# A change to a kernel

A Trainium2 kernel in raw Bass. Each change is traced through the code before it is run; then its result is given, and at the end why.

## The inputs

From the reference program:

~~~python
D_MODEL = 1024
BATCH = 1
SEQ = 256
DEPTH = 2
N_MIXERS = 2
HEAD_DIM = 64
N_HEADS = D_MODEL // HEAD_DIM
N_KV = 4
GQA = N_HEADS // N_KV
ROT_DIM = HEAD_DIM // 4
ROPE_THETA = 500000.0
NORM_EPS = 1e-6
Q_W = N_HEADS * HEAD_DIM
KV_W = N_KV * HEAD_DIM
CMP_LEN = 32
CMP_STRIDE = 16
CMP_HID = 4 * HEAD_DIM
SEL_BLOCK = 64
SEL_COUNT = 8
WINDOW = 256
NSA_Q_BLOCK = 32
NSA_IN = 2 * Q_W + 6 * KV_W + 3 * N_HEADS
MOBA_BLOCK = 256
MOBA_TOPK = 3
MOBA_Q_BLOCK = 8
MOBA_IN = 2 * Q_W + 2 * KV_W
N_A = (DEPTH + 1) // 2
N_B = DEPTH // 2
DEPTH_2 = 1
N_HEADS_A = 8
N_KV_A = 2
GROUP_A = N_HEADS_A // N_KV_A
N_HEADS_B = 8
WINDOW_2 = 128
WIN_BLOCK = 128
T5_BUCKETS = 32
T5_MAX_DIST = 128
GRID_W = 64
NA_ROWS = 8
NA_COLS = 16
PEER_HEADS = 8
PEER_KEYS = 128
N_EXPERTS = PEER_KEYS * PEER_KEYS
PEER_QDIM = 256
PEER_HALF = PEER_QDIM // 2
PEER_TOPK = 16
PEER_CHUNK = 128
EPS = 1e-6
NEG = -1e30
W_QA = N_HEADS_A * HEAD_DIM
W_KVA = N_KV_A * HEAD_DIM
W_B = N_HEADS_B * HEAD_DIM
def setup_inputs(seed=0):
    out = dict(first_inputs(seed))
    for name, value in second_inputs(seed + 1).items():
        if name != "x":
            out[name + "_2"] = value
    return out
def setup_inputs(seed=0):
    import zlib
    import numpy as np
    out = dict(_drawn_inputs(seed))
    spreads = {}
    factors = {'norm_g': 6.432,
     'ada_b': 2.982,
     'nsa_q_norm': 8.0,
     'nsa_k_norm': 8.0,
     'nsa_cmp_pe': 3.628,
     'nsa_cmp_b1': 8.0,
     'nsa_gate_b': 5.795,
     'moba_q_norm': 8.0,
     'moba_k_norm': 8.0,
     'norm1_g_2': 21.429,
     'sink_a_2': 8.0,
     'out_norm_a_2': 44.288,
     'out_norm_b_2': 36.448,
     'final_g_2': 8.618,
     'b_ada_2': 4.033,
     't5_table_2': 8.0,
     'rpb_b_2': 8.0,
     'norm2_g_2': 8.0,
     'w_query_2': 4.751,
     'sub_keys_2': 4.713,
     'u_experts_2': 5.243,
     'v_experts_2': 4.731}
    for name, (base, spread) in spreads.items():
        noise = np.random.default_rng([zlib.crc32(name.encode()), seed]).standard_normal(out[name].shape)
        drawn = base * np.exp(spread * noise) if base else spread * noise
        out[name] = __import__('jax').numpy.asarray(drawn.astype(out[name].dtype))
    for name, factor in factors.items():
        out[name] = (out[name] * factor).astype(out[name].dtype)
    return out
~~~

## The kernel

This version passes the check below. Parts that the changes do not touch are left out, as marked.

~~~python
from contextlib import ExitStack
import numpy as np
import concourse.bass as bass
from concourse import mybir
F32 = mybir.dt.float32
F32R = mybir.dt.float32r
I32 = mybir.dt.int32
U32 = mybir.dt.uint32
ALU = mybir.AluOpType
ACT = mybir.ActivationFunctionType
AX = mybir.AxisListType.X
P = 128
S = 256
NT = S // P
D = 1024
DC = D // P
HD = 64
NH = 16
NKV = 4
GQA = NH // NKV
ROT = HD // 4
HALF = ROT // 2
THETA = 500000.0
EPS = 1e-6
CMP_LEN, CMP_STRIDE = 32, 16
NCMP = (S - CMP_LEN) // CMP_STRIDE + 1
CPAD = 32
CMP_HID = 4 * HD
NPAIR = CMP_LEN * HD // P
NEG = -1e30
FLOOR = -1e29
# ... lines 32 to 39 stand in the diff
BLK = 4
COLS = [("c", 8), ("c_2", 8), ("norm_g", 16), ("ada_b", 48), ("b_ada_2", 48), ("norm1_g_2", 8), ("norm2_g_2", 8),
        ("out_norm_a_2", 4), ("out_norm_b_2", 4), ("nsa_cmp_b1", 4)]
ROWS = [("nsa_q_norm", HD), ("nsa_k_norm", 3 * HD), ("moba_q_norm", HD), ("moba_k_norm", HD), ("nsa_gate_b", 3 * NH),
        ("sink_a_2", HA)]
def offsets(table):
    at, out = 0, {}
    for name, n in table:
        out[name] = (at, at + n)
        at += n
    return out, at
COL_AT, NCOL = offsets(COLS)
ROW_AT, NROW = offsets(ROWS)
class Line:
    def __init__(self, nc, stack, eng, name):
        self.eng, self.sem, self.count, self.seen = eng, stack.enter_context(nc.semaphore(name)), 0, {}
        self.name = name
    def need(self, *marks):
        for m in marks:
            if m is not None and self.seen.get(m[0].name, 0) < m[1]:
                self.eng.wait_ge(m[0], m[1])
                self.seen[m[0].name] = m[1]
    def did(self, inst):
        self.count += 1
        inst.then_inc(self.sem, 1)
        return (self.sem, self.count)
    def last(self):
        return (self.sem, self.count) if self.count else None
class Load:
    def __init__(self, nc, stack, name):
        self.sem, self.n = stack.enter_context(nc.semaphore(name)), 0
    def did(self, inst):
        self.n += 16
        inst.then_inc(self.sem, 16)
        return (self.sem, self.n)
class Bank:
    def __init__(self, tensor):
        self.t, self.free = tensor, None
# ... lines 78 to 80 left out
def build(nc, st, a, dbg):
    V, A, G, T, Y = (Line(nc, st, e, n) for e, n in (
        (nc.vector, "vec"), (nc.scalar, "act"), (nc.gpsimd, "pool"), (nc.tensor, "pe"), (nc.sync, "sp")))
    ve, ac, po, pe, sy = nc.vector, nc.scalar, nc.gpsimd, nc.tensor, nc.sync
    def sb(name, shape, dt=F32):
        return st.enter_context(nc.sbuf_tensor(name, shape, dt))
    arena = sb("arena", [P, ARENA])
    top = [0]
    def carve(shape, stack, dt=F32):
        n = int(np.prod(shape[1:]))
        at = top[0]
        top[0] = at + n
        assert top[0] <= ARENA, (top[0], ARENA)
        stack.callback(top.__setitem__, 0, at)
        view = arena[0:shape[0], at:at + n]
        if dt != F32:
            view = view.bitcast(dt)
        names = "abcd"[:len(shape) - 1]
        if len(shape) == 2:
            return view
        return view.rearrange(f"p ({' '.join(names)}) -> p {' '.join(names)}", **dict(zip(names, shape[1:])))
    stores = []
    def load(dst, src, name, eng=None):
        return Load(nc, st, name).did((eng or sy).dma_start(dst, src))
    def meet(with_loads=False):
        marks = [e.last() for e in (V, A, G, T)]
        for e in (V, A, G, T) if not with_loads else (V, A, G, T, Y):
            e.need(*[m for m in marks if m is not None])
    banks = [Bank(st.enter_context(nc.psum_tensor(f"bank{i}", [P, 512], F32))) for i in range(8)]
    turn = {"proj": 0, "spare": 0}
    spare_pair = [2]
    def proj_bank():
        b = banks[turn["proj"] % 2]
        turn["proj"] += 1
        return b
    def spare_bank():
        b = banks[spare_pair[0] + turn["spare"] % 2]
        turn["spare"] += 1
        return b
    later = []
    def run_later():
        due = later[:]
        later.clear()
        for work in due:
            work()
# ... lines 126 to 129 left out
    causal = sb("causal", [P, S])
    cmp_mask = sb("cmp_mask", [P, NT, CPAD])
    iota_k = sb("iota_k", [P, P])
# ... lines 133 to 137 left out
    gate_row = [sb(f"gate_row{i}", [P, D]) for i in range(2)]
# ... lines 139 to 142 left out
    hkT = sb("hkT", [P, 3, S])
    layers = ExitStack()
    st.callback(layers.close)
    raw_all = sb("raw", [P, 4, D])
    ring = [raw_all[:].rearrange("p a n -> p (a n)")] + [carve([P, DC * WT], layers) for i in range(RING - 1)]
    hT = carve([P, DC, S], layers)
# ... lines 149 to 154 left out
    m_cols = load(cols[:], a["cols"], "ld_cols")
    m_pos = load(pos_i[:], a["pos"], "ld_pos", ac)
# ... lines 157 to 243 left out
    def ask_chunks():
        while chunk_count["asked"] < min(len(chunk_order), chunk_count["used"] + CHUNKS):
            i, (l, j, c) = chunk_count["asked"] % CHUNKS, chunk_order[chunk_count["asked"]]
            src = a["ada_w"][l] if l < 2 else a["w_ada_2"]
# ... lines 248 to 250 left out
    def ada_steps(layer, j):
# ... lines 252 to 256 left out
        if j % 6 >= 4:
            side = j % 2
# ... lines 259 to 266 left out
        if whole:
            w, m_w, slot = stream(a["ada_w"][layer][:, j * WT:(j + 1) * WT], DC, WT)
        for c in range(DC):
            yield
            if whole:
                V.need(m_w)
                src = w[:, c, :]
            else:
# ... lines 275 to 277 left out
                src = chunk_buf[i]
# ... lines 279 to 357 left out
    def scaled_columns(t, factor, shift=None):
        def put(half, bank, m_t):
            e = A if half else V
            e.need(m_t)
            for i in range(4):
                c = 4 * half + i
                dst, src = hT[:, c, t * P:(t + 1) * P], bank[:, i * P:(i + 1) * P]
                add = None if shift is None else shift[:, c:c + 1]
# ... lines 366 to 397 left out
    def project(src, width, use, tile=None):
        w, m_w, slot = tile or stream(src, DC, width)
# ... lines 400 to 409 left out
    def project_cols(src, width, use, tile=None):
        if h_mark[NT - 1] is None:
            run_later()
        w, m_w, slot = tile or stream(src, DC, width)
        for i in range(width // P):
            b = proj_bank()
            T.need(b.free, m_w, *[m for ms in h_mark for m in ms])
            for c in range(DC):
                last = pe.matmul(b.t[:, 0:S], w[:, c, i * P:(i + 1) * P], hT[:, c, :], start=c == 0, stop=c == DC - 1)
            slot_free[slot] = m = T.did(last)
            run_later()
            b.free = use(i, b.t[:, 0:S], m)
            trickle(3)
    hn = sb("head_ms", [P, NH])
    def head_norm(src, dst, n, g, tab, post, tmp, marks, g_heads=None):
        s3, d3, t3 = (v.rearrange("p (h d) -> p h d", d=HD) for v in (src, dst, tmp))
# ... lines 426 to 441 left out
        s_lo = sind[0:np_, tab, 0:HALF].unsqueeze(1).broadcast_to([np_, n, HALF])
        s_hi = sind[0:np_, tab, HALF:ROT].unsqueeze(1).broadcast_to([np_, n, HALF])
# ... lines 444 to 448 left out
    def q_tile_use(qT, j, tab_g, bufs):
        def use(t, ps, m):
            qn, tmp = bufs[t]
            m_src, mq = head_norm(ps, qn[:], 8, tab_g, t, HD ** -0.5, tmp[:], [m])
            def turn_over():
                b = spare_bank()
                T.need(b.free, mq, m_ident)
                for i in range(4):
                    last = pe.transpose(b.t[:, i * P:(i + 1) * P], qn[:, i * P:(i + 1) * P], ident[:])
                A.need(T.did(last))
                b.free = A.did(ac.activation(qT[:, 4 * j:4 * j + 4, t * P:(t + 1) * P],
                                             b.t[:].rearrange("p (i n) -> p i n", i=4), ACT.Copy))
            later.append(turn_over)
            return m_src
        return use
    def kv_tile_use(kT, v_sb, g, bufs):
        def use(t, ps, m):
            kn, tmp = bufs[t]
            dup = kn[:, 2 * P:4 * P + 2 * P]
            m_src, mk = head_norm(ps[:, 0:NKV * HD], kn[:, 0:NKV * HD], NKV, g, t, 1.0, tmp[:, 0:NKV * HD], [m])
            A.need(m_src)
            m_v = A.did(ac.activation(v_sb[:, t, :], ps[:, NKV * HD:2 * NKV * HD], ACT.Copy))
            G.need(mk)
            mk = G.did(po.tensor_copy(dup.rearrange("p (g u d) -> p g u d", g=NKV, u=2),
                                      kn[:, 0:NKV * HD].rearrange("p (g d) -> p g d", g=NKV).unsqueeze(2).broadcast_to(
                                          [P, NKV, 2, HD])))
            def turn_over():
                b = spare_bank()
                T.need(b.free, mk, m_ident)
                for i in range(NKV):
                    last = pe.transpose(b.t[:, i * P:(i + 1) * P], dup[:, i * P:(i + 1) * P], ident[:])
                A.need(T.did(last))
                b.free = A.did(ac.activation(kT[:, :, t * P:(t + 1) * P], b.t[:].rearrange("p (i n) -> p i n", i=NKV),
                                             ACT.Copy))
            later.append(turn_over)
            return m_v
# ... lines 485 to 498 left out
    def attend(heads, branches, q_of, bias_of, first_of, causal_keys, marks, begin, done, sink=None):
# ... lines 500 to 512 left out
        m_sc, m_ex, m_nm, m_tr, m_cp = {}, {}, {}, {}, {}
        def of_heads(x, hs):
            return x[:, hs[0]:hs[-1] + 1:2]
        def scores(u):
            t, w, hs, (k_of, _, _, _) = units[u]
            b = banks[2 + u % 2]
            T.need(b.free, *marks)
            for j, h in enumerate(hs):
                last = pe.matmul(b.t[:, j * w:(j + 1) * w], q_of(h, t), k_of(h, w), start=True, stop=True)
            m_sc[u] = T.did(last)
            V.need(m_sc[u], soft_read["scores"][u % 2])
            for j, h in enumerate(hs):
                m = V.did(ve.tensor_tensor_reduce(
                    out=soft["scores"][u % 2][:, j * w:(j + 1) * w], in0=b.t[:, j * w:(j + 1) * w],
                    in1=bias_of(h, t, w), scale=-1.0, scalar=first_of(h), op0=ALU.add, op1=ALU.min,
                    accum_out=nmax[:, t, h:h + 1]))
            b.free = m
            sunk = sink is not None and hs[-1] < sink.shape[1]
            if sunk:
                V.need(m)
                m = V.did(ve.tensor_tensor(of_heads(esink[:, t, :], hs), of_heads(sink, hs), of_heads(nmax[:, t, :], hs),
                                           ALU.add))
            A.need(m, soft_read["probs"][u % 3])
            for j, h in enumerate(hs):
                m = A.did(ac.activation(soft["probs"][u % 3][:, j * w:(j + 1) * w],
                                        soft["scores"][u % 2][:, j * w:(j + 1) * w], ACT.Exp, scale=-1.0,
                                        bias=nmax[:, t, h:h + 1], accum_out=rsum[:, t, h:h + 1]))
            soft_read["scores"][u % 2] = m
            if sunk:
                m = A.did(ac.activation(of_heads(esink[:, t, :], hs), of_heads(esink[:, t, :], hs), ACT.Exp))
            m_ex[u] = m
        def normalise(u):
            t, w, hs, (_, _, _, gate) = units[u]
            sc, rs = prob_scale[:, u % 2, 0:len(hs)], of_heads(rsum[:, t, :], hs)
# ... lines 547 to 559 left out
        def turned(u):
            t, w, hs, _ = units[u]
# ... lines 562 to 601 left out
    def times_z(zT):
        def done(t, m):
            V.need(m)
            out = []
            for half in range(2):
                cs, ts = slice(4 * half, 4 * half + 4), slice(t * P, (t + 1) * P)
# ... lines 608 to 612 left out
    def gated_out(w_src, layer, stack, begin_next, rstd=None):
# ... lines 614 to 617 left out
        for j in range(2):
            w, m_w, slot = stream(w_src[:, j * WT:(j + 1) * WT], DC, WT)
            for t in range(NT):
                row_of_gate, dst = gate_row[gate][:, j * 512:(j + 1) * 512], x[:, t, j * 512:(j + 1) * 512]
# ... lines 622 to 643 left out
    def z_cols(zT, j):
        def use(i, ps, m):
            A.need(m)
            return A.did(ac.activation(zT[:, 4 * j + i, :], ps, ACT.Silu))
# ... lines 648 to 650 left out
    with ExitStack() as s0:
# ... lines 652 to 679 left out
        def x2_use(i2):
            def use(blk, ps, m):
                V.need(m)
                for g2 in range(2):
                    src = ps[g2 * HD:(g2 + 1) * HD, :].rearrange("p (m u) -> p u m", u=2)
                    for par in range(2):
                        mm = V.did(ve.tensor_copy(x2[par * HD:(par + 1) * HD, 2 * blk + g2, :], src[:, par, :]))
                return mm
            return use
        xpe_mark, xpe_read, hid_mark = [None], [None], [None]
        def cmp_inputs(i):
# ... lines 691 to 693 left out
            for g in range(NKV):
                flat = x2[:, g, :]
                for c0 in (0, 8):
                    src = x2[:, g, c0:c0 + 8 * NCMP].rearrange("p (n c) -> p c n", c=8)
# ... lines 698 to 700 left out
        def cmp_hidden(i):
            w1, m_w, slot = stream(a["nsa_cmp_w1"][i], NPAIR, CMP_HID)
# ... lines 703 to 716 left out
        def cmp_outputs(i):
# ... lines 718 to 723 left out
            if i == 0:
                _, mk = head_norm(b.t[:, 0:HD], kc_n[:, 0:HD], 1, row("nsa_k_norm", 0, HD), NT, 1.0, kc_t[:], [m])
# ... lines 726 to 825 left out
        for j in range(2):
            at = lo + 3 * NH + j * WT
# ... lines 828 to 842 left out
    with ExitStack() as s1:
# ... lines 844 to 849 left out
        zT = carve([P, DC, S], s1)
        project(w_in[:, D:D + WT], WT, kv_tile_use(kT, v1, row("moba_k_norm"), bufs))
        for j in range(2):
            project(w_in[:, j * WT:(j + 1) * WT], WT, q_tile_use(qT, j, row("moba_q_norm"), qbufs))
        for j in range(2):
            project_cols(w_in[:, D + WT + j * WT:D + 2 * WT + j * WT], WT, z_cols(zT, j))
# ... lines 856 to 864 left out
        if "x2" in dbg:
            Y.need(*x_mark)
            stores.append(load(dbg["x2"].rearrange("(t p) d -> p t d", p=P), x[:], "st_x2"))
        finish()
        meet()
    with ExitStack() as s2:
        w_in = a["w_in_2"]
        bias_a = carve([P, HA, 3 * P], s2)
        bias_b = carve([P, NT, HB, S], s2)
        qT = carve([P, NH // 2, S], s2)
        kaT = carve([P, KVA, S], s2)
        kbT = carve([P, HB // 2, S], s2)
# ... lines 877 to 881 left out
        def q_use(first):
            def use(i, ps, m):
                A.need(m)
                return A.did(ac.activation(qT[:, first + i, :], ps, ACT.Copy, scale=HD ** -0.5))
            return use
        project_cols(w_in[:, 0:wa], wa, q_use(0))
        m_ba = load(bias_a[:], a["bias_a"], "ld_ba", ac)
        def ka_use(i, ps, m):
            V.need(m)
            for g in range(KVA):
                for dup in range(2):
                    mm = V.did(ve.tensor_copy(kaT[dup * HD:(dup + 1) * HD, g, :], ps[g * HD:(g + 1) * HD, :]))
            return mm
        kv_w, *kv_rest = stream(w_in[:, wa:wa + 2 * wk], DC, 2 * wk)
        project_cols(None, wk, ka_use, (kv_w[:, :, 0:wk], *kv_rest))
        def v_use(dst):
            def use(t, ps, m):
                V.need(m)
                return V.did(ve.tensor_copy(dst[:, t, :], ps))
            return use
        project(None, wk, v_use(va), (kv_w[:, :, wk:2 * wk], *kv_rest))
        at = wa + 2 * wk
        project_cols(w_in[:, at:at + WT], WT, q_use(HA // 2))
        m_bb = load(bias_b[:], a["bias_b"], "ld_bb", ac)
        def kb_use(i, ps, m):
            V.need(m)
            return V.did(ve.tensor_copy(kbT[:, i, :], ps))
        project_cols(w_in[:, at + WT:at + 2 * WT], WT, kb_use)
        project(w_in[:, at + 2 * WT:at + 3 * WT], WT, v_use(vb))
        V.need(m_rows)
        m_ns = V.did(ve.tensor_scalar(nsink[:], row("sink_a_2"), -1.0, None, ALU.mult))
# ... lines 913 to 919 left out
        def normed(t, m):
            A.need(m, squares_read[0])
            V.need(m)
            for half in range(2):
                bank, cs = banks[6 + half].t[:].rearrange("p (c q) -> p c q", c=4), slice(4 * half, 4 * half + 4)
                m_s = A.did(ac.activation(squares[:, cs, :], bank, ACT.Square))
                V.need(m_s)
                for c in range(4):
                    mv = V.did(ve.tensor_scalar(hT[:, 4 * half + c, t * P:(t + 1) * P], bank[:, c, :],
                                                norm_cols[:, 4 * half + c:4 * half + c + 1], None, ALU.mult))
                banks[6 + half].free = mv
            oz_mark[t] = [banks[6].free, banks[7].free]
            def sum_squares():
# ... lines 933 to 940 left out
                b.free = V.did(ve.tensor_scalar(rstds[:, t, :], b.t[:, 0:2], 1.0 / (HA * HD), EPS, ALU.mult, ALU.add))
                G.need(b.free, m_pow)
                V.need(G.did(po.tensor_tensor(rstds[:, t, :], rstds[:, t, :], pow_half[:, 0:2], ALU.pow)))
            later.append(sum_squares)
# ... lines 945 to 952 left out
        run_later()
        begin, finish = modulated(2, col("norm2_g_2"), 24, 32)
        gated_out(a["w_out_2"], 2, s2, begin, lambda t, half: rstds[:, t, half:half + 1])
        assert not fillers
        if "x3" in dbg:
            Y.need(*x_mark)
            stores.append(load(dbg["x3"].rearrange("(t p) d -> p t d", p=P), x[:], "st_x3"))
        finish()
        run_later()
        meet()
    split = {}
    for name in ("u", "v"):
        split[name] = [[sb(f"{name}_{part}{k}", [P, D], F32R) for k in range(2)] for part in ("hi", "lo")]
# ... lines 966 to 992 stand in the diff
        k = slot % 2
        u_hi, u_lo = (quad[slot][x].rearrange("p (c e) -> p c e", c=DC) for x in range(2))
        n = 0
        for c in range(DC):
            for u, h in ((u_hi, h_hi), (u_hi, h_lo), (u_lo, h_hi)):
# ... lines 998 to 1023 stand in the diff
        sy.dma_start(raw_all[:, slot, :], a["u"][bass.ds(b, 1)].rearrange("o p n -> (o p) n")).then_inc(s_quad[slot], 16)
    def quad_split(b, turn, slot):
        ac.wait_ge(s_quad[slot], turn * 16 + 16)
        if not isinstance(b, int):
            ac.wait_ge(s_z, b - 1)
        ac.activation(quad[slot][0], raw_all[:, slot, :], ACT.Copy).then_inc(s_uhi, 1)
# ... lines 1030 to 1060 stand in the diff
        V.need(*[m for ms in h_mark for m in ms])
# ... lines 1062 to 1083 stand in the diff
        best_i = carve([P, PH, PTOP], s3, U32)
        rank_u = carve([P, 2, PH, PTOP], s3, U32)
        rank = carve([P, 2, PH, PTOP], s3)
# ... lines 1087 to 1092 stand in the diff
            V.need(m)
            V.did(ve.max_index(idx[:, 0:8], vals[:, 0:8], src))
            m = V.did(ve.match_replace(work, vals[:, 0:8], src, -3.4e38))
            V.need(m)
# ... lines 1097 to 1119 stand in the diff
            b = i * 4 + k
            z_product(b, k)
            ac.wait_ge(s_z, b + 3)
            ac.activation(mat[:, bass.ds(b, 1), :].rearrange("p o t -> p (o t)"), zbank[k % 2].t[:, 0:S],
                          ACT.Gelu_apprx_tanh).then_inc(s_gelu, 1)
            if ahead:
                if isinstance(b, int):
                    sy.wait_ge(s_ulo, b + 3)
# ... lines 1128 to 1148 stand in the diff
            V.did(ve.tensor_scalar(rank_u[:, 0], best_i, 4, None, ALU.logical_shift_right))
            m = V.did(ve.tensor_scalar(rank_u[:, 1], best_i, 15, None, ALU.bitwise_and))
            V.need(m)
            m = V.did(ve.tensor_copy(rank, rank_u))
            for side in range(2):
                V.need(m, m_iota)
                m = V.did(ve.tensor_tensor(eq, rank[:, side].unsqueeze(3).broadcast_to([P, PH, PTOP, PTOP]),
# ... lines 1156 to 1162 stand in the diff
            V.need(m)
            m = V.did(ve.tensor_tensor(weight[:, t], best, best[:, :, 0:1].broadcast_to([P, PH, PTOP]), ALU.subtract))
        A.need(m)
        m = A.did(ac.activation(weight, weight, ACT.Exp))
        for t in range(NT):
            V.need(m, V.last())
            mm = V.did(ve.tensor_reduce(gsum, weight[:, t], AX, ALU.add))
            V.need(mm)
            mm = V.did(ve.reciprocal(gsum, gsum))
            V.need(mm)
            mm = V.did(ve.tensor_tensor(hk[:, t, 2], weight[:, t], gsum.unsqueeze(2).broadcast_to([P, PH, PTOP]), ALU.mult))
            b = banks[2 + t]
            T.need(mm, b.free)
            for i in range(3):
                last = pe.transpose(b.t[:, i * P:(i + 1) * P], hk[:, t, i].rearrange("p h k -> p (h k)"), ident[:])
            mm = T.did(last)
            V.need(mm)
            b.free = V.did(ve.tensor_copy(hkT[:, :, t * P:(t + 1) * P], b.t[:, 0:3 * P].rearrange("p (i n) -> p i n", i=3)))
# ... lines 1181 to 1267 stand in the diff
    def rest_block(i, k, ahead=2, stop=False):
        ac.wait_ge(s_z, at(i, k) + 3)
        ac.wait_ge(s_a, at(i, k) + 1)
        ac.activation(zg[k], zbank[k].t[:, 0:S], ACT.Gelu_apprx_tanh).then_inc(s_gelu, 1)
        ve.wait_ge(s_gelu, at(i, k) + 3)
        ve.tensor_tensor(zg[k], zg[k], block_of(i, k), ALU.mult).then_inc(s_mul, 1)
        if ahead >= 2:
# ... lines 1275 to 1285 stand in the diff
    rest_block(PK // 2 - 1, 0, ahead=1)
    rest_block(PK // 2 - 1, 1, ahead=0, stop=True)
    for e in (ve, ac, pe):
        e.wait_ge(s_out, PK + 2)
    tmp = arena[:, 0:D]
    sy.wait_ge(s_ulo, PK + 2)
    final_g = raw_all[:, 0, :]
    m_fg = load(final_g, a["final_g"].broadcast_to([P, D]), "ld_final_g")
    V.need(*[m for m in (A.last(),) if m])
    for t in range(NT):
        V.need(V.last())
        for h in range(2):
            m = V.did(ve.tensor_tensor(tmp[:, h * 512:(h + 1) * 512], outb[2 * t + h].t[:],
                                       gate_row[1][:, h * 512:(h + 1) * 512], ALU.mult))
        V.need(m)
        m = V.did(ve.tensor_tensor(x[:, t, :], x[:, t, :], tmp, ALU.add))
        m = row_rstd(stat[:, t:t + 1], x[:, t, :], D, [m], tmp)
        V.need(m, m_fg)
        m = V.did(ve.scalar_tensor_tensor(out=x[:, t, :], in0=x[:, t, :], scalar=stat[:, t:t + 1],
                                          in1=final_g, op0=ALU.mult, op1=ALU.mult))
        Y.need(m)
        stores.append(load(a["out"].rearrange("(t p) d -> t p d", p=P)[t], x[:, t, :], f"st_out{t}"))
    for m in stores:
        sy.wait_ge(*m)
# ... lines 1310 to 1316 left out
def kernel(**inputs):
# ... lines 1318 to 1323 left out
    arrays["cols"] = _np.concatenate([f[n].reshape(-1, P) for n, _ in COLS]).T
    arrays["rows"] = _np.concatenate([f[n].reshape(-1) for n, _ in ROWS])[None, :]
    pos = f["positions"][0]
    cpos = pos[_np.minimum(_np.arange(CPAD) * CMP_STRIDE + CMP_LEN - 1, S - 1)]
# ... lines 1328 to 1331 left out
    for n in ("nsa_w_in", "nsa_w_out", "moba_w_in", "moba_w_out", "w_in_2", "w_out_2", "w_query_2", "nsa_cmp_w1", "nsa_cmp_w2"):
# ... lines 1333 to 1338 left out
    tok = _np.arange(S)
# ... lines 1340 to 1346 left out
    arrays["bias_b"] = bb.reshape(HB, NT, P, S).transpose(2, 1, 0, 3)
    arrays["keysT"] = f["sub_keys_2"][0].reshape(2 * PH, PK, P).transpose(2, 0, 1)
    arrays["u"] = f["u_experts_2"][0].reshape(PK, PK, DC, P).transpose(1, 3, 2, 0).reshape(PK, P, D)
    arrays["v"] = f["v_experts_2"][0].reshape(PK, PK, D).transpose(1, 0, 2)
# ... lines 1351 to 1357 left out
    aps["out"] = nc.dram_tensor("out", (S, D), F32, kind="ExternalOutput").ap()
# ... lines 1359 to 1362 left out
~~~

## The check

Each version is built for the chip and then run in the instruction-level simulator with its race detector on. The run must end, and the outputs must be finite and agree with the reference within bounds. A version can fail by a data race, a semaphore race, a deadlock, NaN or inf, wrong values, a read of memory that it has not written, or a refusal by the build. The simulator fills memory that was never written with NaN and refuses most reads of bytes that still belong to an earlier tile.

## Change 1, to the kernel above

~~~diff
--- before.py
+++ after.py
@@ -32,8 +32,11 @@
 WT = 512
 RING = 3
 ARENA = 32768
-KEEP = 48
 TOK = 8
+FIRST_Z = 48
+LEAD = 2
+TAIL_Z = 4
+KEEP = FIRST_Z + LEAD + S // TOK + TAIL_Z
 HA, HB = 8, 8
 KVA = 2
 PH, PK, PTOP = 8, 128, 16
@@ -966,27 +969,22 @@
     raw = {name: [raw_all[:, 2 * n + k, :] for k in range(2)] for n, name in enumerate(("u", "v"))}
     h_hi, h_lo = sb("h_hi", [P, DC, S], F32R), sb("h_lo", [P, DC, S], F32R)
     a_hi, a_lo = ([sb(f"a_{part}{k}", [P, S], F32R) for k in range(2)] for part in ("hi", "lo"))
+    zpast = [gate_row[0][:, k * S:(k + 1) * S] for k in range(2)]
     def new_sem(name):
         return st.enter_context(nc.semaphore(name))
     s_load = {(n, k): new_sem(f"s_load_{n}{k}") for n in ("u", "v") for k in range(2)}
-    s_uhi, s_ulo, s_vhi, s_vlo, s_z, s_gelu, s_a, s_out = (
-        new_sem(n) for n in ("s_uhi", "s_ulo", "s_vhi", "s_vlo", "s_z", "s_gelu", "s_a", "s_out"))
-    for e, s in ((ac, s_uhi), (po, s_ulo), (ac, s_vhi), (ve, s_vlo), (pe, s_z), (ac, s_gelu), (ve, s_a), (pe, s_out)):
+    s_uhi, s_ulo, s_vhi, s_vlo, s_z, s_gelu, s_a, s_out, s_link = (
+        new_sem(n) for n in ("s_uhi", "s_ulo", "s_vhi", "s_vlo", "s_z", "s_gelu", "s_a", "s_out", "s_link"))
+    for e, s in ((ac, s_uhi), (po, s_ulo), (ac, s_vhi), (ve, s_vlo), (pe, s_z), (ac, s_gelu), (ve, s_a), (pe, s_out), (ve, s_link)):
         e.sem_inc(s, 2)
     mat = arena[:, 0:PK * S].rearrange("p (e t) -> p e t", e=PK)
     zbank, outb = banks[0:2], banks[4:8]
+    quad = [(split[n][0][k][:], split[n][1][k][:]) for n in ("u", "v") for k in range(2)]
+    s_quad = [new_sem(f"s_load_quad{k}") for k in range(4)]
     def at(i, k):
         return i * 2 + k
-    def load_block(name, i, k, s_split):
-        sy.wait_ge(s_split, at(i, k) + 1)
-        sy.dma_start(raw[name][k], a[name][bass.ds(at(i, k), 1)].rearrange("o p n -> (o p) n")).then_inc(s_load[name, k], 16)
-    def split_hi(name, i, k, s_hi, s_used, first):
-        ac.wait_ge(s_load[name, k], (i - first) * 16 + 16)
-        ac.wait_ge(s_used, at(i, k) + 1)
-        ac.activation(split[name][0][k][:], raw[name][k], ACT.Copy).then_inc(s_hi, 1)
-    def split_lo(eng, name, i, k, s_hi, s_lo):
-        eng.wait_ge(s_hi, at(i, k) + 3)
-        eng.tensor_tensor(split[name][1][k][:], raw[name][k], split[name][0][k][:].bitcast(F32), ALU.subtract).then_inc(s_lo, 1)
+    def block_of(i, k):
+        return mat[:, bass.ds(at(i, k), 1), :].rearrange("p o t -> p (o t)")
     def z_product(b, slot):
         pe.wait_ge(s_ulo, b + 3)
         pe.wait_ge(s_gelu, b + 1)
@@ -998,26 +996,21 @@
                 last = pe.matmul(zbank[k].t[:, 0:S], u[:, c, :], h[:, c, :], start=n == 0, stop=n == 3 * DC - 1)
                 n += 1
         last.then_inc(s_z, 1)
-    def out_product(i, k, start=False, stop=False, kept=False):
-        pe.wait_ge(s_vlo, at(i, k) + 3)
-        if kept:
-            pe.wait_ge(s_vlo_g, at(i, k) + 3)
-        pe.wait_ge(s_a, at(i, k) + 3)
+    def out_matmuls(b, k, slot, start=False, stop=False):
+        pe.wait_ge(s_vlo, b + 3)
+        pe.wait_ge(s_a, b + 3)
         for t in range(NT):
             for n, (x, y) in enumerate(((a_hi, 0), (a_hi, 1), (a_lo, 0))):
                 for h in range(2):
                     last = pe.matmul(outb[2 * t + h].t[:], x[k][:, t * P:(t + 1) * P],
-                                     split["v"][y][k][:, h * 512:(h + 1) * 512], start=start and n == 0,
+                                     quad[slot][y][:, h * 512:(h + 1) * 512], start=start and n == 0,
                                      stop=stop and n == 2, skip_group_check=True)
         last.then_inc(s_out, 1)
-    def split_a(i, k, src, link):
-        ve.wait_ge(s_out, at(i, k) + 1)
-        ve.tensor_copy(a_hi[k][:], src).then_inc(link, 1)
-        return lambda n: (ve.wait_ge(link, n), ve.tensor_tensor(a_lo[k][:], src, a_hi[k][:].bitcast(F32), ALU.subtract).then_inc(s_a, 1))
-    def block_of(i, k):
-        return mat[:, bass.ds(at(i, k), 1), :].rearrange("p o t -> p (o t)")
-    quad = [(split[n][0][k][:], split[n][1][k][:]) for n in ("u", "v") for k in range(2)]
-    s_quad = [new_sem(f"s_load_quad{k}") for k in range(4)]
+    def split_a(b, k, src):
+        ve.wait_ge(s_out, b + 1)
+        ve.tensor_copy(a_hi[k][:], src).then_inc(s_link, 1)
+        ve.wait_ge(s_link, b + 3)
+        ve.tensor_tensor(a_lo[k][:], src, a_hi[k][:].bitcast(F32), ALU.subtract).then_inc(s_a, 1)
     def quad_load(b, slot):
         if not isinstance(b, int):
             sy.wait_ge(s_ulo, b - 1)
@@ -1030,31 +1023,22 @@
         po.wait_ge(s_uhi, b + 3)
         po.tensor_tensor(quad[slot][1], raw_all[:, slot, :], quad[slot][0].bitcast(F32), ALU.subtract).then_inc(s_ulo, 1)
     def u_load(i, k):
-        load_block("u", i, k, s_ulo)
+        sy.wait_ge(s_ulo, at(i, k) + 1)
+        sy.dma_start(raw["u"][k], a["u"][bass.ds(at(i, k), 1)].rearrange("o p n -> (o p) n")).then_inc(s_load["u", k], 16)
     def u_split(i, k):
-        split_hi("u", i, k, s_uhi, s_z, KEEP // 2 + 1)
-        split_lo(po, "u", i, k, s_uhi, s_ulo)
+        ac.wait_ge(s_load["u", k], (i - FIRST_Z // 2 - 1) * 16 + 16)
+        ac.wait_ge(s_z, at(i, k) + 1)
+        ac.activation(split["u"][0][k][:], raw["u"][k], ACT.Copy).then_inc(s_uhi, 1)
+        po.wait_ge(s_uhi, at(i, k) + 3)
+        po.tensor_tensor(split["u"][1][k][:], raw["u"][k], split["u"][0][k][:].bitcast(F32), ALU.subtract).then_inc(s_ulo, 1)
     def v_split(i, k):
-        load_block("v", i, k, s_vlo)
-        split_hi("v", i, k, s_vhi, s_out, KEEP // 2)
-        split_lo(ve, "v", i, k, s_vhi, s_vlo)
-    s_vhalf, s_vlo_g = new_sem("s_vhalf"), new_sem("s_vlo_g")
-    s_load_kept = [new_sem(f"s_load_vkept{k}") for k in range(2)]
-    po.sem_inc(s_vlo_g, 2)
-    def kept_v(i, k):
         sy.wait_ge(s_vlo, at(i, k) + 1)
-        sy.wait_ge(s_vlo_g, at(i, k) + 1)
-        sy.dma_start(raw["v"][k], a["v"][bass.ds(at(i, k), 1)].rearrange("o p n -> (o p) n")).then_inc(s_load_kept[k], 16)
-        ac.wait_ge(s_load_kept[k], i * 16 + 16)
+        sy.dma_start(raw["v"][k], a["v"][bass.ds(at(i, k), 1)].rearrange("o p n -> (o p) n")).then_inc(s_load["v", k], 16)
+        ac.wait_ge(s_load["v", k], (i - KEEP // 2) * 16 + 16)
         ac.wait_ge(s_out, at(i, k) + 1)
-        for h in range(2):
-            cs = slice(512 * h, 512 * h + 512)
-            ac.activation(split["v"][0][k][:, cs], raw["v"][k][:, cs], ACT.Copy).then_inc(s_vhalf, 1)
-        for h, (e, done) in enumerate(((po, s_vlo_g), (ve, s_vlo))):
-            cs = slice(512 * h, 512 * h + 512)
-            e.wait_ge(s_vhalf, at(i, k) * 2 + 1 + h)
-            e.tensor_tensor(split["v"][1][k][:, cs], raw["v"][k][:, cs], split["v"][0][k][:, cs].bitcast(F32),
-                            ALU.subtract).then_inc(done, 1)
+        ac.activation(split["v"][0][k][:], raw["v"][k], ACT.Copy).then_inc(s_vhi, 1)
+        ve.wait_ge(s_vhi, at(i, k) + 3)
+        ve.tensor_tensor(split["v"][1][k][:], raw["v"][k], split["v"][0][k][:].bitcast(F32), ALU.subtract).then_inc(s_vlo, 1)
     def after(i, k):
         return (i, 1) if k == 0 else (i + 1, 0)
     with ExitStack() as s3:
@@ -1062,22 +1046,13 @@
         m_hh = V.did(ve.tensor_copy(h_hi[:], hT[:]))
         V.need(m_hh)
         m_hl = V.did(ve.tensor_tensor(h_lo[:], hT[:], h_hi[:].bitcast(F32), ALU.subtract))
-        top[0] = max(top[0], KEEP * S)
+        top[0] = max(top[0], FIRST_Z * S)
         qsT = carve([P, 2 * PH, S], s3)
         keysT = carve([P, 2 * PH, PK], s3)
-        for j in range(4):
-            def use(i, ps, m, j=j):
-                A.need(m)
-                return A.did(ac.activation(qsT[:, 4 * j + i, :], ps, ACT.Copy))
-            project_cols(a["w_query_2"][:, j * WT:(j + 1) * WT], WT, use)
-            if j == 0:
-                m_keys = load(keysT, a["keysT"], "ld_keys", ac)
-        m_q = A.last()
         sc = carve([P, NT, 2 * PH, PK], s3)
         sc2 = carve([P, 2, PK], s3)
-        top_v = carve([P, PH, 2, PTOP], s3)
-        top_i = carve([P, PH, 2, PTOP], s3, U32)
-        top_f = carve([P, PH, 2, PTOP], s3)
+        top_v, top_f = (carve([P, NT, PH, 2, PTOP], s3) for _ in range(2))
+        top_i = carve([P, NT, PH, 2, PTOP], s3, U32)
         cand, eq = (qsT[:, 8 * x:8 * x + 8, :].rearrange("p (h) (i j) -> p h i j", j=PTOP) for x in range(2))
         cand2 = carve([P, 2, PTOP * PTOP], s3)
         best = carve([P, PH, PTOP], s3)
@@ -1087,6 +1062,7 @@
         hk = carve([P, NT, 3, PH, PTOP], s3)
         weight = carve([P, NT, PH, PTOP], s3)
         gsum = carve([P, PH], s3)
+        m_keys = load(keysT, a["keysT"], "ld_keys", ac)
         def top16(src, work, vals, idx, marks):
             V.need(V.last(), *marks)
             m = V.did(ve.max(vals[:, 0:8], src))
@@ -1097,23 +1073,35 @@
             m = V.did(ve.max(vals[:, 8:16], work))
             V.need(m)
             return V.did(ve.max_index(idx[:, 8:16], vals[:, 8:16], work))
+        m_scored = []
+        def scores(j, m_q):
+            for t in range(NT):
+                b = banks[2 + t]
+                T.need(b.free, m_q, m_keys)
+                for i in range(4):
+                    hh = 4 * j + i
+                    last = pe.matmul(b.t[:, i * PK:(i + 1) * PK], qsT[:, hh, t * P:(t + 1) * P], keysT[:, hh, :],
+                                     start=True, stop=True)
+                m = T.did(last)
+                m_scored[:] = [m]
+                A.need(m)
+                b.free = m_sc = A.did(ac.activation(sc[:, t, 4 * j:4 * j + 4, :], b.t[:].rearrange("p (i n) -> p i n", i=4),
+                                                    ACT.Copy))
+                for hh in range(4 * j, 4 * j + 4):
+                    top16(sc[:, t, hh, :], sc2[:, hh % 2, :], top_v[:, t, hh // 2, hh % 2, :], top_i[:, t, hh // 2, hh % 2, :],
+                          [m_sc])
+        for j in range(4):
+            def use(i, ps, m, j=j):
+                A.need(m)
+                return A.did(ac.activation(qsT[:, 4 * j + i, :], ps, ACT.Copy))
+            project_cols(a["w_query_2"][:, j * WT:(j + 1) * WT], WT, use)
+            later.append(lambda j=j, m_q=A.last(): scores(j, m_q))
         Y.need(slot_free[0])
         for k in range(4):
             quad_load(k, k)
+        run_later()
+        for k in range(4):
             quad_split(k, 0, k)
-        m_sc = {}
-        for t in range(NT):
-            for q in range(4):
-                b = banks[2 + q % 2]
-                T.need(b.free, m_q, m_keys)
-                for i in range(4):
-                    hh = 4 * q + i
-                    last = pe.matmul(b.t[:, i * PK:(i + 1) * PK], qsT[:, hh, t * P:(t + 1) * P], keysT[:, hh, :],
-                                     start=True, stop=True)
-                m = m_scored = T.did(last)
-                A.need(m, V.last())
-                b.free = m_sc[t, q] = A.did(ac.activation(sc[:, t, 4 * q:4 * q + 4, :],
-                                                          b.t[:].rearrange("p (i n) -> p i n", i=4), ACT.Copy))
         for e in (T, Y, A, G):
             e.need(m_hl, T.last(), A.last())
         def kept_block(i, k, ahead):
@@ -1128,21 +1116,18 @@
                     ac.wait_ge(s_z, b + 3)
                 quad_load(b + 4, k)
                 quad_split(b + 4, i + 1, k)
-        with nc.Fori(0, KEEP // 4 - 1, engines=(mybir.EngineType.SP, mybir.EngineType.Activation, mybir.EngineType.Pool,
-                                                mybir.EngineType.PE)) as i:
+        with nc.Fori(0, FIRST_Z // 4 - 1, engines=(mybir.EngineType.SP, mybir.EngineType.Activation, mybir.EngineType.Pool,
+                                                   mybir.EngineType.PE)) as i:
             for k in range(4):
                 kept_block(i, k, True)
         for k in range(4):
-            kept_block(KEEP // 4 - 1, k, k < 2)
+            kept_block(FIRST_Z // 4 - 1, k, k < 2)
         for t in range(NT):
-            for hh in range(2 * PH):
-                m = top16(sc[:, t, hh, :], sc2[:, hh % 2, :], top_v[:, hh // 2, hh % 2, :], top_i[:, hh // 2, hh % 2, :],
-                          [m_sc[t, hh // 4]])
-            V.need(m)
-            m = V.did(ve.tensor_copy(top_f, top_i))
-            V.need(m, m_scored)
-            m = V.did(ve.tensor_tensor(cand, top_v[:, :, 0, :].unsqueeze(3).broadcast_to([P, PH, PTOP, PTOP]),
-                                       top_v[:, :, 1, :].unsqueeze(2).broadcast_to([P, PH, PTOP, PTOP]), ALU.add))
+            V.need(V.last())
+            m = V.did(ve.tensor_copy(top_f[:, t], top_i[:, t]))
+            V.need(m, *m_scored)
+            m = V.did(ve.tensor_tensor(cand, top_v[:, t, :, 0, :].unsqueeze(3).broadcast_to([P, PH, PTOP, PTOP]),
+                                       top_v[:, t, :, 1, :].unsqueeze(2).broadcast_to([P, PH, PTOP, PTOP]), ALU.add))
             for h in range(PH):
                 m = top16(cand[:, h].rearrange("p i j -> p (i j)"), cand2[:, h % 2, :], best[:, h, :], best_i[:, h, :], [m])
             V.need(m)
@@ -1156,7 +1141,7 @@
                                            iota_k[:, 0:PTOP].unsqueeze(1).unsqueeze(1).broadcast_to([P, PH, PTOP, PTOP]),
                                            ALU.is_equal))
                 V.need(m)
-                m = V.did(ve.tensor_tensor(eq, eq, top_f[:, :, side, :].unsqueeze(2).broadcast_to([P, PH, PTOP, PTOP]),
+                m = V.did(ve.tensor_tensor(eq, eq, top_f[:, t, :, side, :].unsqueeze(2).broadcast_to([P, PH, PTOP, PTOP]),
                                            ALU.mult))
                 V.need(m)
                 m = V.did(ve.tensor_reduce(hk[:, t, side], eq, AX, ALU.add))
@@ -1181,87 +1166,163 @@
         if "hk" in dbg:
             Y.need(V.last())
             stores.append(load(dbg["hk"], hkT[:], "st_hk"))
-        meet()
-    meet(with_loads=True)
+            V.need(stores[-1])
+        m_hkT = V.last()
     layers.close()
-    n_quad = S // TOK // 4
-    s_oh, s_ohg, s_gm, s_gc, s_gx = (new_sem(n) for n in ("s_onehot", "s_onehot_g", "s_gatemm", "s_gatecopy", "s_gatemul"))
-    raw_oh = raw_all[:].rearrange("p (k x) (j n) -> p k x j n", k=2, n=P)
-    nq = TOK // 4
-    for e, s, n in ((ve, s_oh, 8), (po, s_ohg, 4), (pe, s_gm, 4 * nq), (ac, s_gc, 4 * nq), (ve, s_gx, 4 * nq)):
-        e.sem_inc(s, n)
+    n_group, nq = S // TOK, TOK // 4
+    s_one, s_weighted, s_gm, s_gc, s_gx, s_past = (
+        new_sem(n) for n in ("s_one", "s_weighted", "s_gate_mm", "s_gate_copy", "s_gate_mul", "s_past"))
+    one_hot = [split["v"][0][k][:].rearrange("p (j n) -> p j n", j=TOK) for k in range(2)]
+    weighted = [raw_all[:, 2 + k, :].rearrange("p (j n) -> p j n", j=TOK) for k in range(2)]
     iota_w = iota_k[:].unsqueeze(1).broadcast_to([P, TOK, P])
-    for e in (ve, ac, po):
-        e.wait_ge(s_gelu, KEEP + 2)
-        e.wait_ge(s_ulo, KEEP + 4)
-    def one_hots(i, k):
-        g = i * 4 + k
-        def tokens(side):
-            return hkT[:, side, bass.ds(g * TOK, TOK)].unsqueeze(2).broadcast_to([P, TOK, P])
-        ve.wait_ge(s_gm, (g + 3) * nq)
-        ve.tensor_tensor(raw_oh[:, k % 2, 1], iota_w, tokens(1), ALU.is_equal).then_inc(s_oh, 1)
-        po.wait_ge(s_oh, g * 2 + 9)
-        po.tensor_tensor(raw_oh[:, k % 2, 1], raw_oh[:, k % 2, 1], tokens(2), ALU.mult).then_inc(s_ohg, 1)
-        ve.tensor_tensor(raw_oh[:, k % 2, 0], iota_w, tokens(0), ALU.is_equal).then_inc(s_oh, 1)
-    def gate_group(i, k):
-        g = i * 4 + k
-        one_hots(i, k)
-        pe.wait_ge(s_oh, g * 2 + 10)
-        pe.wait_ge(s_ohg, g + 5)
-        pe.wait_ge(s_gx, (g + 1) * nq)
-        for q in range(nq):
+    zpast_used = [0, 0]
+    def gate_banks(g):
+        return [banks[2 + (nq * g + q) % 6] for q in range(nq)]
+    def one_hots(g):
+        k = g % 2
+        if g == 0:
+            ve.wait_ge(s_ulo, FIRST_Z + 2)
+            ve.wait_ge(s_z, FIRST_Z + 2)
+        if g >= 2:
+            ve.wait_ge(s_gm, nq * (g - 1))
+        ve.tensor_tensor(one_hot[k], iota_w, hkT[:, 0, g * TOK:(g + 1) * TOK].unsqueeze(2).broadcast_to([P, TOK, P]),
+                         ALU.is_equal).then_inc(s_one, 1)
+        for j in range(TOK):
+            t = g * TOK + j
+            last = ve.tensor_scalar(weighted[k][:, j, :], iota_k[:], hkT[:, 1, t:t + 1], hkT[:, 2, t:t + 1], ALU.is_equal,
+                                    ALU.mult)
+        last.then_inc(s_weighted, 1)
+    def gate_matmuls(g):
+        pe.wait_ge(s_one, g + 1)
+        pe.wait_ge(s_weighted, g + 1)
+        if g >= 3:
+            pe.wait_ge(s_gc, nq * (g - 2))
+            pe.wait_ge(s_gx, nq * (g - 2))
+        for q, b in enumerate(gate_banks(g)):
             for j in range(4):
-                last = pe.matmul(banks[nq * k + q].t[:, j * P:(j + 1) * P], raw_oh[:, k % 2, 0, 4 * q + j, :],
-                                 raw_oh[:, k % 2, 1, 4 * q + j, :], start=True, stop=True)
+                last = pe.matmul(b.t[:, j * P:(j + 1) * P], one_hot[g % 2][:, 4 * q + j, :].bitcast(F32),
+                                 weighted[g % 2][:, 4 * q + j, :], start=True, stop=True)
             last.then_inc(s_gm, 1)
-        for q in range(nq):
-            ac.wait_ge(s_gm, (g + 4) * nq + q + 1)
-            ac.activation(mat[:, KEEP:PK, bass.ds(g * TOK + 4 * q, 4)],
-                          banks[nq * k + q].t[:].rearrange("p (k e) -> p e k", k=4)[:, KEEP:PK, :],
-                          ACT.Copy).then_inc(s_gc, 1)
-    def multiply(i, k):
-        g = i * 4 + k
-        for q in range(nq):
-            ve.wait_ge(s_gc, (g + 4) * nq + q + 1)
-            dst = mat[:, 0:KEEP, bass.ds(g * TOK + 4 * q, 4)]
-            ve.tensor_tensor(dst, banks[nq * k + q].t[:].rearrange("p (k e) -> p e k", k=4)[:, 0:KEEP, :], dst,
+    def known(g):
+        return FIRST_Z + LEAD + g + 1
+    def gate_tokens(g, q):
+        return slice(g * TOK + 4 * q, g * TOK + 4 * q + 4)
+    def gate_copies(g):
+        for q, b in enumerate(gate_banks(g)):
+            ac.wait_ge(s_gm, nq * g + q + 1)
+            ac.activation(mat[:, known(g):PK, gate_tokens(g, q)],
+                          b.t[:].rearrange("p (k e) -> p e k", k=4)[:, known(g):PK, :], ACT.Copy).then_inc(s_gc, 1)
+    def gate_multiplies(g):
+        ve.wait_ge(s_gelu, known(g) + 2)
+        for q, b in enumerate(gate_banks(g)):
+            ve.wait_ge(s_gm, nq * g + q + 1)
+            dst = mat[:, 0:known(g), gate_tokens(g, q)]
+            ve.tensor_tensor(dst, b.t[:].rearrange("p (k e) -> p e k", k=4)[:, 0:known(g), :], dst,
                              ALU.mult).then_inc(s_gx, 1)
-    gate_group(0, 0)
-    gate_group(0, 1)
-    for k in (2, 3):
-        gate_group(0, k)
-        multiply(0, k - 2)
-    with nc.Fori(1, n_quad) as i:
-        for k in range(4):
-            gate_group(i, k)
-            multiply(i if k >= 2 else i - 1, (k - 2) % 4)
-    multiply(n_quad - 1, 2)
-    multiply(n_quad - 1, 3)
-    total = (S // TOK + 4) * nq
-    for e in (ve, ac, pe, po, sy):
-        e.wait_ge(s_gx, total)
-    s_link = new_sem("s_link")
-    ve.sem_inc(s_link, 2)
-    def kept_a(i, k):
-        split_a(i, k, block_of(i, k), s_link)(at(i, k) + 3)
-    kept_v(0, 0)
-    kept_a(0, 0)
-    kept_a(0, 1)
-    kept_v(0, 1)
-    out_product(0, 0, start=True, kept=True)
-    with nc.Fori(0, KEEP // 2 - 1) as i:
-        kept_a(i + 1, 0)
-        kept_v(i + 1, 0)
-        out_product(i, 1, kept=True)
-        kept_a(i + 1, 1)
-        kept_v(i + 1, 1)
-        out_product(i + 1, 0, kept=True)
-    last_kept = (KEEP // 2 - 1, 1)
-    ac.sem_inc(s_vhi, KEEP)
-    sy.wait_ge(s_vlo_g, KEEP + 2)
-    v_split(KEEP // 2, 0)
+    def gelus(b, done):
+        k = b % 2
+        ac.wait_ge(s_z, b + 3)
+        if done:
+            ac.wait_ge(s_past, zpast_used[k])
+            last = ac.activation(zpast[k][:, 0:done], zbank[k].t[:, 0:done], ACT.Gelu_apprx_tanh)
+        if done < S:
+            last = ac.activation(mat[:, b, done:S], zbank[k].t[:, done:S], ACT.Gelu_apprx_tanh)
+        last.then_inc(s_gelu, 1)
+    def past_multiply(b, done):
+        k = b % 2
+        ve.wait_ge(s_gelu, b + 3)
+        if done:
+            ve.tensor_tensor(mat[:, b, 0:done], mat[:, b, 0:done], zpast[k][:, 0:done], ALU.mult).then_inc(s_past, 1)
+            past_count[0] += 1
+            zpast_used[k] = past_count[0]
+    past_count = [0]
+    def u_next(b):
+        if b < KEEP:
+            u_load(b // 2, b % 2)
+            u_split(b // 2, b % 2)
+    ac.wait_ge(*m_hkT)
+    po.wait_ge(*m_hkT)
+    for b in range(FIRST_Z, FIRST_Z + LEAD):
+        z_product(b, b % 2)
+        gelus(b, 0)
+        u_next(b + 2)
+    one_hots(0)
+    one_hots(1)
+    for g in range(n_group):
+        b = FIRST_Z + LEAD + g
+        z_product(b, b % 2)
+        gate_matmuls(g)
+        gelus(b, g * TOK)
+        u_next(b + 2)
+        gate_copies(g)
+        past_multiply(b, g * TOK)
+        gate_multiplies(g)
+        if g + 2 < n_group:
+            one_hots(g + 2)
+    s_vquad = [new_sem(f"s_load_vquad{k}") for k in range(4)]
+    def v_slot(b):
+        return (b + 2) % 4
+    def v_quad_load(b):
+        slot = v_slot(b)
+        if b >= 4:
+            sy.wait_ge(s_vlo, b - 1)
+        elif slot >= 2:
+            sy.wait_ge(s_gm, nq * n_group)
+        else:
+            sy.wait_ge(s_ulo, KEEP - 2 + slot + 3)
+        sy.dma_start(raw_all[:, slot, :], a["v"][b]).then_inc(s_vquad[slot], 16)
+    def v_quad_hi(b):
+        slot = v_slot(b)
+        ac.wait_ge(s_vquad[slot], 16 * (b // 4) + 16)
+        if b >= 4:
+            ac.wait_ge(s_out, b - 1)
+        elif slot >= 2:
+            ac.wait_ge(s_gm, nq * n_group)
+        else:
+            ac.wait_ge(s_z, KEEP - 2 + slot + 3)
+        ac.activation(quad[slot][0], raw_all[:, slot, :], ACT.Copy).then_inc(s_vhi, 1)
+    def v_quad_lo(b):
+        slot = v_slot(b)
+        ve.wait_ge(s_vhi, b + 3)
+        ve.tensor_tensor(quad[slot][1], raw_all[:, slot, :], quad[slot][0].bitcast(F32), ALU.subtract).then_inc(s_vlo, 1)
+    for b in range(2):
+        v_quad_load(b)
+    for b in range(FIRST_Z + LEAD + n_group, KEEP):
+        z_product(b, b % 2)
+        gelus(b, S)
+        past_multiply(b, S)
+        u_next(b + 2)
+        if b == KEEP - TAIL_Z:
+            v_quad_hi(0)
+            v_quad_lo(0)
+        if b == KEEP - TAIL_Z + 1:
+            v_quad_hi(1)
+            v_quad_lo(1)
+    for e in (ve, pe):
+        e.wait_ge(s_gx, nq * n_group)
+        e.wait_ge(s_gc, nq * n_group)
+    ve.wait_ge(s_past, past_count[0])
+    def kept_a(b):
+        split_a(b, b % 2, mat[:, b, :])
+    kept_a(0)
+    for b in range(KEEP):
+        if b + 2 < KEEP:
+            v_quad_load(b + 2)
+            v_quad_hi(b + 2)
+            v_quad_lo(b + 2)
+        if b + 1 < KEEP:
+            kept_a(b + 1)
+        if b < KEEP - 1:
+            out_matmuls(b, b % 2, v_slot(b), start=b == 0)
+    first = KEEP // 2
+    for k in range(2):
+        sy.wait_ge(s_vlo, KEEP - 4 + k + 3)
+        u_load(first, k)
+        ac.wait_ge(s_out, KEEP - 4 + k + 3)
+        u_split(first, k)
+    v_split(first, 0)
     z_product(KEEP, 0)
-    out_product(*last_kept, kept=True)
+    out_matmuls(KEEP - 1, 1, v_slot(KEEP - 1))
     zg = [hkT[:, k, :] for k in range(2)]
     s_mul = new_sem("s_mul")
     ve.sem_inc(s_mul, 2)
@@ -1275,11 +1336,11 @@
             u_load(i + 1, k)
             u_split(i + 1, k)
         ve.wait_ge(s_mul, at(i, k) - KEEP + 3)
-        split_a(i, k, zg[k], s_link)(at(i, k) + 3)
+        split_a(at(i, k), k, zg[k])
         if ahead >= 1:
             v_split(*after(i, k))
             z_product(at(i, k) + 1, 1 - k)
-        out_product(i, k, stop=stop)
+        out_matmuls(at(i, k), k, 2 + k, stop=stop)
     with nc.Fori(KEEP // 2, PK // 2 - 1) as i:
         rest_block(i, 0)
         rest_block(i, 1)
~~~

### Trace

1. Hunks in order.
- Constants: KEEP becomes 48 + 2 + 32 + 4 = 86, and FIRST_Z = 48.
- Helpers: `zpast` is laid over `gate_row[0]`; `s_link` moves up; `quad` is shared; `out_matmuls` and `split_a` are indexed by block.
- `u_load`/`u_split`/`v_split` are rewritten and `kept_v` goes, with its `s_vlo_g` waits.
- s3: `top_v`/`top_f`/`top_i` gain an NT axis, the `keysT` load moves up, and scoring runs through `later` in banks 2 and 3.
- The Fori runs to FIRST_Z/4 - 1, and top-k reads per-t tiles.
- `meet()` goes and `m_hkT` replaces it. The gate phase is unrolled with `s_one`, `s_weighted`, `s_gm`, `s_gc`, `s_gx`, `s_past` and banks 2..7. V blocks go through four slots.
- `rest_block` calls the new helpers.

2. Arena. The carve starts at 17515: qsT to 21611, keysT 23659, sc 27755, sc2 28011, top_v/top_f/top_i 29547, cand2 30059, small tiles to about 31859 of 32768. It fits.

3. Does the moved keys load overwrite live s2 data? keysT at 21611..23659 covers part of `bias_b`. The earlier placement came after one more `stream`. The load is issued by Scalar (`ac`), and what Scalar has waited for by then is not traced here, so this stays unresolved.

4. Scoring. `scores(j, m_q)` takes `A.last()` when the lambda is made, after all four `use` calls of j. Banks 2 and 3 are guarded by `b.free`; projections use 0 and 1. `cand` and `eq` lie over qsT, and `V.need(m, *m_scored)` waits for the last score matmul. `run_later()` issues j=3 before `e.need(m_hl, T.last(), A.last())`, so gelus into mat 0..47 follow every ring and hT read.

5. Is s3 scratch safe without `meet()`? `ac.wait_ge(*m_hkT)` precedes the first gelu at arena 12288. `m_hkT` is the last V count, and the transposes of hk precede that V copy. `one_hots(0)` reads tokens 0..7, from the t=0 copy, which `V.need(m, V.last())` at t=1 waited for. Tokens 128 and up are read from g=16, after V has waited on `s_gelu` for blocks gelu'd behind `m_hkT`. Ordered.

6. One-hot buffers. `one_hot` is quad[2..3] hi and `weighted` is raw_all 2..3. `s_ulo >= 50` and `s_z >= 50` mean blocks 0..47 are split and multiplied, freeing both. For g=2, `s_gm >= 2` means group 0 is done. The two pointer scalars are both F32; the operands are legal.

7. U counts. at=50: `s_ulo >= 51` is block 48, the load wait is (25-25)*16+16 = 16, and `s_z >= 51` is block 48. at=86: i=43 waits 304, the 19th even load; 50, 52, ..., 84 are 18 and 86 is the next. This agrees.

8. Gate values. g=0: b=50, known=51, and `s_gelu >= 53` is block 50. Blocks 0..50 are multiplied, 51..127 receive gates. g=1: b=51, done=8; tokens 0..7 of block 51 hold group 0's gates, go through `zpast` and `past_multiply`, and tokens 8.. go direct. g=31: b=81, done=248. Blocks 82..85 have done=256 and every gate present. `zpast_used` for b=53 is 1, the count left by b=51. Values are right.

9. PE reuse of gate banks. g=0 uses 2,3; g=1 uses 4,5; g=2 uses 6,7; g=3 uses 2,3 again after `s_gc >= 2` and `s_gx >= 2`. PE writes are therefore ordered behind both readers.

10. Are the two readers ordered with each other? Scalar: `ac.wait_ge(s_gm, nq * g + q + 1)`, then an activation from `b.t[...][:, known(g):PK, :]`. Vector: `ve.wait_ge(s_gelu, known(g) + 2)`, `ve.wait_ge(s_gm, nq * g + q + 1)`, then a `tensor_tensor` from columns 0:known(g) of the same `b.t`. The removed `multiply` held `ve.wait_ge(s_gc, (g + 4) * nq + q + 1)`, so its read came after Scalar's.

For g=0, q=0 the bank is 2. Vector needs `s_gelu` 53 and `s_gm` 1. Scalar's increment to 53 comes from `gelus(50, 0)`, issued before `u_split` of block 52 and before `gate_copies(0)`, so it says nothing about the copy. Nothing makes Scalar wait for `s_gx` either. Once `s_gm` is 1, both may read bank 2 on all 128 partitions.

The PSUM page of the Trainium skill counts a ScalarE read with a VectorE read of one bank and quadrant as a collision, disjoint columns included, with wrong data for the readers. Splitting the columns at known(g) is no defence. The printed code elsewhere orders such pairs: `V.need(m_s)` in `normed`, `A.need(m_src)` in `kv_tile_use`. The pair repeats for g=1 (banks 4, 5) through g=31.

11. V slots. v_slot(0)=2 waits `s_gm >= 64`; v_slot(2)=0 waits `s_ulo >= 87` and `s_z >= 87`, both block 84. b=4: `s_vlo >= 3` and `s_out >= 3` are block 0. `kept_a(b+1)` waits `s_out >= b+2`, block b-1, already issued. No cycle.

12. Hand-over. Block 86: `s_vlo >= 85` frees slot 0 (block 82) and `s_out >= 85` agrees. `v_split(43, 0)` waits `s_vlo >= 87` and `s_out >= 87`, block 84 in slot 2. `out_matmuls(85, 1, 3)` uses v_slot(85) = 87 % 4 = 3. Before banks 4..7 become outputs, PE waits for all of `s_gx` and `s_gc`. `split_a` at b=86 waits `s_link >= 89`, 2 + 87. All counts agree.

13. Weighing. Counts, values and slots close, and no cycle was found. The finding is step 10: Scalar and Vector read one gate bank with no edge between them, where an `s_gc` wait stood. The remaining doubt is whether the check reports two reads of a bank; step 3 is weaker. The forecast is a PSUM bank conflict in group 0, bank 2.

Verdict before the run: it fails with a data race (chance of passing: 35 in 100).

### Result

The version failed with a data race.

~~~text
PsumBankConflict: PSUM bank conflict (core 0): Activation READ(bank2) and the earlier DVE READ(bank2) both use PSUM bank 2, partitions 0-31, and nothing orders them: the earlier instruction is DVE instruction #1283 and engine Activation is only synchronized with DVE instructions through #1273.
Prior Instruction I-5683 : DVE TensorTensor wait:S[s_gate_mm]>=1 out=[dt.float32@arena_set:[[32768, 128], [256, 51], [1, 4]]] in=[dt.float32@bank2_set:[[512, 128], [1, 51], [128, 4]], dt.float32@arena_set:[[32768, 128], [256, 51], [1, 4]]] op=AluOpType.mult  update:S[s_gate_mul]++1
Current Instruction I-5677 : ACT Activation wait:S[s_gate_mm]>=1 out=[dt.float32@arena_set+13056:[[32768, 128], [256, 77], [1, 4]]] in=[dt.float32@bank2_set+51:[[512, 128], [1, 77], [128, 4]], 0, 1, 0] func=ActivationFunctionType.Copy  update:S[s_gate_copy]++1
~~~

## Trying a fix

Step 10 found this: DVE #1283, the `s_gate_mul` multiply, and the Activation feeding `s_gate_copy` both wait only for `s_gate_mm` >= 1 before reading bank2. The repair must order each pair; Vector waiting on `s_gc` restores the old direction for every group.

~~~diff
--- before.py
+++ after.py
@@ -1216,5 +1216,5 @@
         ve.wait_ge(s_gelu, known(g) + 2)
         for q, b in enumerate(gate_banks(g)):
-            ve.wait_ge(s_gm, nq * g + q + 1)
+            ve.wait_ge(s_gc, nq * g + q + 1)
             dst = mat[:, 0:known(g), gate_tokens(g, q)]
             ve.tensor_tensor(dst, b.t[:].rearrange("p (k e) -> p e k", k=4)[:, 0:known(g), :], dst,
~~~

`s_gc` starts at 0 and rises once per copy, so count nq * g + q + 1 names the copy of the same bank, itself behind `s_gm`. Scalar reaches that copy without waiting for that group's multiply, so no cycle appears. PE reuse after three groups still waits for both readers. The counts of the V slots and the hand-over close in the code, but the run had not reached them; a hidden fault there is the remaining risk. Chance of passing: 83 in 100.

The patched version passed the check.

The patch cures the fault: each multiply now follows its bank's copy. Both reads had waited on `s_gate_mm`, but the try's "both wait only" is false of Vector, which also had `ve.wait_ge(s_gelu, known(g) + 2)`. The pass confirms the order and finds no cycle in simulation; the patched version was not run on a chip. By the printed code, making `gate_copies` wait on `s_gx` in place of this wait would also serve; that version was not run.

## Why change 1 failed

The deciding rule is the PSUM page's and the message's: two engines on one bank and quadrant need an order, even for two reads at disjoint columns. Before the change, the `s_gc` wait in `multiply` supplied it. The page measured overlapping ScalarE and VectorE reads as an error with wrong data, so on a chip the gates could come out wrong where they overlap.

The trace in hindsight. Step 10 decided it, down to the first group and its bank. The recount agrees on arena 31859, load wait 304, `s_gm` 64, and hand-over waits 85, 87 and 89.

Step 3, the moved `keysT` load, was left unresolved. The patched version has that load unchanged, so the check settles it for the simulator only. Step 13's doubt, whether two reads of a bank are reported, is settled: they are. The patched version also keeps the slot and counter schemes of steps 6 to 9, 11 and 12; only the wait that step 10 questions differs.

To carry over. Two different engines among TensorE, ScalarE and VectorE that access the same PSUM bank and quadrant need an order between them, even when both only read; disjoint columns do not separate them. When a change replaces a wait on one reader's semaphore by a wait on the producer's, check that something still orders the two readers.
